# Reordering of weight-split, activation-split and matmul steps around the first RMS norm and the recurrent block's output projection

A Trainium2 kernel in raw Bass, reviewed for correctness before it was run.

## The reference

~~~python
import jax, jax.numpy as jnp
from jax import lax
import numpy as np
D_MODEL = 1024
BATCH = 1
SEQ = 1024
DEPTH = 2
DEC_BATCH = 8
DEC_SEQ = 4
PAST_LEN = 256
PAGE_SIZE = 128
N_A_LAYERS = DEPTH // 2
N_B_LAYERS = DEPTH - N_A_LAYERS
D_RNN = D_MODEL
N_LRU_BLOCKS = 8
LRU_BLOCK = D_RNN // N_LRU_BLOCKS
LRU_C = 8.0
CONV_A_WIDTH = 4
N_HEADS = 16
HEAD_DIM = D_MODEL // N_HEADS
D_FF = 3 * D_MODEL
CONV_F_WIDTH = 3
Q_BLOCK = 128
FORGET_BIAS_OFFSET = 3.0
RMS_EPS = 1e-6
kernel_name = "yoco_hawk_fox_convffn_step"
def rmsnorm(x, g):
    xf = x.astype(jnp.float32)
    y = xf * lax.rsqrt(jnp.mean(xf * xf, axis=-1, keepdims=True) + RMS_EPS)
    return (y * g.astype(jnp.float32)).astype(x.dtype)
def causal_dwconv(x, prev, w, b):
    width = w.shape[0]
    t = x.shape[1]
    xp = jnp.concatenate([prev.astype(x.dtype), x], axis=1)
    y = xp[:, 0:t] * w[0]
    for j in range(1, width):
        y = y + xp[:, j:j + t] * w[j]
    return y + b, xp[:, xp.shape[1] - (width - 1):]
def _lin_combine(c1, c2):
    a1, b1 = c1
    a2, b2 = c2
    return a1 * a2, a2 * b1 + b2
def linear_recurrence(a, b, h0):
    b = b.at[:, 0].add(a[:, 0] * h0)
    _, h = lax.associative_scan(_lin_combine, (a, b), axis=1)
    return h, h[:, -1]
def rglru_block(x, p, i, conv_prev, h_prev):
    bsz, t, _ = x.shape
    h = rmsnorm(x, p["norm_a_g"][i])
    proj = jnp.einsum("btd,de->bte", h, p["w_a_in"][i])
    gate_branch, rec = proj[..., :D_RNN], proj[..., D_RNN:]
    xc, conv_new = causal_dwconv(rec, conv_prev, p["conv_a_w"][i], p["conv_a_b"][i])
    gates = jnp.einsum("btnc,ncg->btng", xc.reshape(bsz, t, N_LRU_BLOCKS, LRU_BLOCK),
                       p["w_a_gate"][i]) + p["b_a_gate"][i]
    gates = jax.nn.sigmoid(gates.astype(jnp.float32))
    r = gates[..., :LRU_BLOCK].reshape(bsz, t, D_RNN)
    ig = gates[..., LRU_BLOCK:].reshape(bsz, t, D_RNN)
    log_a = LRU_C * r * jax.nn.log_sigmoid(p["lru_lambda"][i].astype(jnp.float32))
    a = jnp.exp(log_a)
    b = jnp.sqrt(-jnp.expm1(2.0 * log_a)) * ig * xc.astype(jnp.float32)
    hs, h_last = linear_recurrence(a, b, h_prev.astype(jnp.float32))
    y = hs.astype(x.dtype) * jax.nn.gelu(gate_branch, approximate=True)
    return x + jnp.einsum("btr,rd->btd", y, p["w_a_out"][i]), conv_new, h_last
def conv_ffn(x, p, l, prev):
    h = rmsnorm(x, p["norm_f_g"][l])
    proj = jnp.einsum("btd,de->bte", h, p["w_f_in"][l])
    gate, up = proj[..., :D_FF], proj[..., D_FF:]
    gate, conv_new = causal_dwconv(gate, prev, p["conv_f_w"][l], p["conv_f_b"][l])
    y = jax.nn.gelu(gate, approximate=True) * up
    return x + jnp.einsum("btf,fd->btd", y, p["w_f_out"][l]), conv_new
def shared_kv(x, p):
    bsz, t, _ = x.shape
    hd = N_HEADS * HEAD_DIM
    h = rmsnorm(x, p["norm_kv_g"])
    proj = jnp.einsum("btd,de->bte", h, p["w_kv"])
    k = proj[..., :hd].reshape(bsz, t, N_HEADS, HEAD_DIM)
    v = proj[..., hd:2 * hd].reshape(bsz, t, N_HEADS, HEAD_DIM)
    logf = jax.nn.log_sigmoid(proj[..., 2 * hd:].astype(jnp.float32) + p["b_forget"].astype(jnp.float32))
    return k, v, logf
def fox_attention(x, p, j, k, v, fk, fq, kpos, qpos):
    bsz, t, _ = x.shape
    h = rmsnorm(x, p["norm_b_g"][j])
    q = jnp.einsum("btd,de->bte", h, p["w_q"][j]).reshape(bsz, t, N_HEADS, HEAD_DIM)
    qb = min(Q_BLOCK, t)
    nqb = t // qb
    q_blocks = q.reshape(bsz, nqb, qb, N_HEADS, HEAD_DIM).transpose(1, 0, 2, 3, 4)
    fq_blocks = fq.reshape(bsz, nqb, qb, N_HEADS).transpose(1, 0, 3, 2)
    pos_blocks = qpos.reshape(nqb, qb)
    fk_t = jnp.swapaxes(fk, 1, 2)
    scale = HEAD_DIM ** -0.5
    def one_block(args):
        q_blk, fq_blk, pos_blk = args
        s = jnp.einsum("bqhd,bkhd->bhqk", q_blk, k, preferred_element_type=jnp.float32) * scale
        s = s + fq_blk[..., :, None] - fk_t[:, :, None, :]
        mask = kpos[None, :] <= pos_blk[:, None]
        s = jnp.where(mask, s, -jnp.inf)
        pr = jax.nn.softmax(s, axis=-1)
        return jnp.einsum("bhqk,bkhd->bqhd", pr.astype(v.dtype), v)
    o = lax.map(one_block, (q_blocks, fq_blocks, pos_blocks))
    o = o.transpose(1, 0, 2, 3, 4).reshape(bsz, t, N_HEADS * HEAD_DIM)
    return x + jnp.einsum("bte,ed->btd", o, p["w_o"][j])
def trunk(x, lru_h0, lru_conv0, ffn_conv0, past, p):
    lru_h_new, lru_conv_new, ffn_conv_new = [], [], []
    layer = 0
    for i in range(N_A_LAYERS):
        x, c_new, h_new = rglru_block(x, p, i, lru_conv0[i], lru_h0[i])
        x, f_new = conv_ffn(x, p, layer, ffn_conv0[layer])
        lru_h_new.append(h_new)
        lru_conv_new.append(c_new)
        ffn_conv_new.append(f_new)
        layer += 1
    k_new, v_new, logf_new = shared_kv(x, p)
    if past is None:
        k_all, v_all, logf_all = k_new, v_new, logf_new
    else:
        k_all = jnp.concatenate([past[0], k_new.astype(past[0].dtype)], axis=1)
        v_all = jnp.concatenate([past[1], v_new.astype(past[1].dtype)], axis=1)
        logf_all = jnp.concatenate([past[2].astype(jnp.float32), logf_new], axis=1)
    f_cum = jnp.cumsum(logf_all, axis=1)
    t = x.shape[1]
    tk = k_all.shape[1]
    kpos = jnp.arange(tk, dtype=jnp.int32)
    qpos = kpos[tk - t:]
    fq = f_cum[:, tk - t:]
    for j in range(N_B_LAYERS):
        x = fox_attention(x, p, j, k_all, v_all, f_cum, fq, kpos, qpos)
        x, f_new = conv_ffn(x, p, layer, ffn_conv0[layer])
        ffn_conv_new.append(f_new)
        layer += 1
    y = rmsnorm(x, p["norm_out_g"])
    return (y, k_new, v_new, logf_new, jnp.stack(lru_h_new, axis=0),
            jnp.stack(lru_conv_new, axis=0), jnp.stack(ffn_conv_new, axis=0))
def setup_inputs(seed: int = 0) -> dict:
    key = jax.random.key(seed)
    ks = jax.random.split(key, 32)
    f32 = jnp.float32
    def nrm(k, shape, scale=1.0):
        return jax.random.normal(k, shape, f32) * scale
    n_pages = PAST_LEN // PAGE_SIZE
    n_used = DEC_BATCH * n_pages
    n_phys = n_used + max(1, n_used // 4)
    hd = N_HEADS * HEAD_DIM
    page_table = jax.random.permutation(ks[0], n_phys)[:n_used].reshape(DEC_BATCH, n_pages).astype(jnp.int32)
    u = jax.random.uniform(ks[1], (N_A_LAYERS, D_RNN), f32, minval=0.9, maxval=0.999)
    s = u ** (1.0 / LRU_C)
    lru_lambda = jnp.log(s) - jnp.log1p(-s)
    return {
        "x_prompt": nrm(ks[2], (BATCH, SEQ, D_MODEL)),
        "x_sample": nrm(ks[3], (DEC_BATCH, DEC_SEQ, D_MODEL)),
        "cache_k": nrm(ks[4], (n_phys, PAGE_SIZE, N_HEADS, HEAD_DIM)),
        "cache_v": nrm(ks[5], (n_phys, PAGE_SIZE, N_HEADS, HEAD_DIM)),
        "cache_logf": jax.nn.log_sigmoid(FORGET_BIAS_OFFSET + nrm(ks[6], (n_phys, PAGE_SIZE, N_HEADS))),
        "state_lru_h": nrm(ks[7], (N_A_LAYERS, DEC_BATCH, D_RNN), 0.5),
        "state_lru_conv": nrm(ks[8], (N_A_LAYERS, DEC_BATCH, CONV_A_WIDTH - 1, D_RNN)),
        "state_ffn_conv": nrm(ks[9], (DEPTH, DEC_BATCH, CONV_F_WIDTH - 1, D_FF)),
        "page_table": page_table,
        "norm_a_g": 1.0 + nrm(ks[10], (N_A_LAYERS, D_MODEL), 0.05),
        "w_a_in": nrm(ks[11], (N_A_LAYERS, D_MODEL, 2 * D_RNN), D_MODEL ** -0.5),
        "conv_a_w": nrm(ks[12], (N_A_LAYERS, CONV_A_WIDTH, D_RNN), CONV_A_WIDTH ** -0.5),
        "conv_a_b": nrm(ks[13], (N_A_LAYERS, D_RNN), 0.01),
        "w_a_gate": nrm(ks[14], (N_A_LAYERS, N_LRU_BLOCKS, LRU_BLOCK, 2 * LRU_BLOCK), LRU_BLOCK ** -0.5),
        "b_a_gate": nrm(ks[15], (N_A_LAYERS, N_LRU_BLOCKS, 2 * LRU_BLOCK), 0.01),
        "lru_lambda": lru_lambda,
        "w_a_out": nrm(ks[16], (N_A_LAYERS, D_RNN, D_MODEL), D_RNN ** -0.5),
        "norm_f_g": 1.0 + nrm(ks[17], (DEPTH, D_MODEL), 0.05),
        "w_f_in": nrm(ks[18], (DEPTH, D_MODEL, 2 * D_FF), D_MODEL ** -0.5),
        "conv_f_w": nrm(ks[19], (DEPTH, CONV_F_WIDTH, D_FF), CONV_F_WIDTH ** -0.5),
        "conv_f_b": nrm(ks[20], (DEPTH, D_FF), 0.01),
        "w_f_out": nrm(ks[21], (DEPTH, D_FF, D_MODEL), D_FF ** -0.5),
        "norm_kv_g": 1.0 + nrm(ks[22], (D_MODEL,), 0.05),
        "w_kv": nrm(ks[23], (D_MODEL, 2 * hd + N_HEADS), D_MODEL ** -0.5),
        "b_forget": FORGET_BIAS_OFFSET + nrm(ks[24], (N_HEADS,), 0.5),
        "norm_b_g": 1.0 + nrm(ks[25], (N_B_LAYERS, D_MODEL), 0.05),
        "w_q": nrm(ks[26], (N_B_LAYERS, D_MODEL, hd), D_MODEL ** -0.5),
        "w_o": nrm(ks[27], (N_B_LAYERS, hd, D_MODEL), hd ** -0.5),
        "norm_out_g": 1.0 + nrm(ks[28], (D_MODEL,), 0.05),
    }
def reference(x_prompt, x_sample, cache_k, cache_v, cache_logf, state_lru_h, state_lru_conv,
              state_ffn_conv, page_table, norm_a_g, w_a_in, conv_a_w, conv_a_b, w_a_gate, b_a_gate,
              lru_lambda, w_a_out, norm_f_g, w_f_in, conv_f_w, conv_f_b, w_f_out, norm_kv_g, w_kv,
              b_forget, norm_b_g, w_q, w_o, norm_out_g):
    p = dict(norm_a_g=norm_a_g, w_a_in=w_a_in, conv_a_w=conv_a_w, conv_a_b=conv_a_b,
             w_a_gate=w_a_gate, b_a_gate=b_a_gate, lru_lambda=lru_lambda, w_a_out=w_a_out,
             norm_f_g=norm_f_g, w_f_in=w_f_in, conv_f_w=conv_f_w, conv_f_b=conv_f_b, w_f_out=w_f_out,
             norm_kv_g=norm_kv_g, w_kv=w_kv, b_forget=b_forget, norm_b_g=norm_b_g, w_q=w_q, w_o=w_o,
             norm_out_g=norm_out_g)
    bsz = x_prompt.shape[0]
    h0 = jnp.zeros((N_A_LAYERS, bsz, D_RNN), jnp.float32)
    c0 = jnp.zeros((N_A_LAYERS, bsz, CONV_A_WIDTH - 1, D_RNN), x_prompt.dtype)
    f0 = jnp.zeros((DEPTH, bsz, CONV_F_WIDTH - 1, D_FF), x_prompt.dtype)
    (y_prompt, k_prompt, v_prompt, logf_prompt, lru_h_prompt, lru_conv_prompt,
     ffn_conv_prompt) = trunk(x_prompt, h0, c0, f0, None, p)
    dec_batch = x_sample.shape[0]
    past_len = page_table.shape[1] * cache_k.shape[1]
    k_past = cache_k[page_table].reshape(dec_batch, past_len, N_HEADS, HEAD_DIM)
    v_past = cache_v[page_table].reshape(dec_batch, past_len, N_HEADS, HEAD_DIM)
    logf_past = cache_logf[page_table].reshape(dec_batch, past_len, N_HEADS)
    (y_sample, k_sample, v_sample, logf_sample, lru_h_sample, lru_conv_sample,
     ffn_conv_sample) = trunk(x_sample, state_lru_h, state_lru_conv, state_ffn_conv,
                              (k_past, v_past, logf_past), p)
    return (y_prompt, y_sample, k_prompt, v_prompt, logf_prompt, lru_h_prompt, lru_conv_prompt,
            ffn_conv_prompt, k_sample, v_sample, logf_sample, lru_h_sample, lru_conv_sample,
            ffn_conv_sample)
_drawn_inputs = setup_inputs
def setup_inputs(seed=0):
    import zlib
    import numpy as np
    out = dict(_drawn_inputs(seed))
    spreads = {}
    factors = {'b_a_gate': 8.0, 'conv_f_b': 7.586, 'norm_b_g': 5.232}
    for name, (base, spread) in spreads.items():
        noise = np.random.default_rng([zlib.crc32(name.encode()), seed]).standard_normal(out[name].shape)
        drawn = base * np.exp(spread * noise) if base else spread * noise
        out[name] = __import__('jax').numpy.asarray(drawn.astype(out[name].dtype))
    for name, factor in factors.items():
        out[name] = (out[name] * factor).astype(out[name].dtype)
    return out
~~~

## The kernel before

This version passed the check below.

Parts that the change does not touch are left out, as marked.

~~~python
from contextlib import ExitStack
import numpy as np
import concourse.bass as bass
from concourse import mybir
F32 = mybir.dt.float32
F32R = mybir.dt.float32r
BF16 = mybir.dt.bfloat16
I32 = mybir.dt.int32
ALU = mybir.AluOpType
ACT = mybir.ActivationFunctionType
P = 128
D = 1024
KT = D // P
SEQ = 1024
DB, DS = 8, 4
NS = DB * DS
T = SEQ + NS
CH = T // 3
TAIL = SEQ - 2 * CH
NH, HD = 16, 64
NHP = NH // 2
PAST, PAGE = 256, 128
NPG = PAST // PAGE
DF = 3 * D
FT = 6
FSTEPS = DF // P // FT
FJ = 2 * FT + KT
NQB = SEQ // P
WA, WF = 4, 3
EPS = 1e-6
NEG = -3.0e38
SCALE = HD ** -0.5
DK = PAST + NS
YCHUNKS = [(0, 384), (384, 768), (768, 1056)]
B_CONSTS = 6 + DB * NPG
UNITS = 1 + 2 * NQB
# ... lines 37 to 41 left out
J_FG = J_F0 + FSTEPS * FJ
J_QKV = J_FG + 1
J_O = J_QKV + 3 * NHP
EARLY = 5
HK = KT // 2
J_LATE = J_O + EARLY
J_F1 = J_LATE + KT
J_END = J_F1 + FSTEPS * FJ
BLOCKS = [7, 6, 1, 0, 5, 4, 3, 2]
UNIT_OF = [None] + [(h, i) for h in range(2) for i in BLOCKS]
HI_SLOTS = [1, 6, 13]
LO_SLOTS = [2, 7, 14]
Q_SLOT, K_SLOT = 11, 15
STEPS = [4, 3, 2, 4, 5, 4, 3, 4, 3, 4, 3, 5, 4, 4, 3, 4, 3, 5, 5]
CHUNKS = [(r, ch) for r in range(3) for ch in ((2, 1, 0) if r == 2 else (0, 1, 2))]
LAST_STEPS = [0, 0, 0] + 14 * [4] + [2, 2]
LAST_HI = [3, 6, 9, 12, 15]
LAST_LO = {4: 1, 7: 2, 10: 3, 13: 4, 16: 5}
YO_HOME = {4: 1, 5: 2, 6: 0, 7: 3}
PVS = 1 + NQB
GLO = 32
def hybrid_step_kernel(nc, ins, outs):
    ctx = ExitStack()
    with ctx:
# ... lines 66 to 74 left out
        def sem(name):
            return ctx.enter_context(nc.semaphore(name))
        o_x7 = end[0] + 4 * (KT - 1) * T
        X = at("X", [P, KT, T], F32, region(KT * T))
        o_x = region(2 * KT * T)
        end_x = o_x + 8 * KT * T
        XH = at("XH", [P, KT, T], F32R, o_x)
        XL = at("XL", [P, KT, T], F32R, o_x + 4 * KT * T)
        RES = at("RES", [P, KT, T], F32, o_x)
        o_y = region(2 * KT * T)
        end_y = o_y + 8 * KT * T
        YH = at("YH", [P, KT, T], F32R, o_y)
        YL = at("YL", [P, KT, T], F32R, o_y + 4 * KT * T)
        WR = at("WR", [P, 2, KT * P], F32, region(2 * KT * P))
        WH = at("WH", [P, 2, KT * P], F32R, region(2 * KT * P))
        WL = at("WL", [P, 2, KT * P], F32R, region(2 * KT * P))
        RS = at("RS", [P, T], F32, region(T))
        o_u = region(2 * T)
        U = at("U", [P, 2, T], F32, o_u)
# ... lines 94 to 104 left out
        RW = SEQ + WA - 1 + DB * (DS + WA - 1)
        CW = RW - (WA - 1)
# ... lines 107 to 109 left out
        GR = at("GR", [P, 2, T], F32, o); o += 8 * T
        GI = at("GI", [P, 2, T], F32, o); o += 8 * T
        TM = at("TM", [P, 2, T], F32, o); o += 8 * T
        XCH = at("XCH", [P, T], F32R, o); o += 4 * T
        XCL = at("XCL", [P, T], F32R, o); o += 4 * T
        GWH = at("GWH", [P, KT, 2 * P], F32R, o); o += 8 * KT * P
        GWL = at("GWL", [P, KT, 2 * P], F32R, o); o += 8 * KT * P
        assert o <= end_x
        GWR = at("GWR", [P, KT, 2 * P], F32, o_xc)
        SQ = [GR[:, 0, :], GR[:, 1, :], GI[:, 0, :], GI[:, 1, :], TM[:, 0, :], TM[:, 1, :], U[:, 0, :], U[:, 1, :]]
# ... lines 120 to 127 left out
        FYH = at("FYH", [P, FT, T], F32R, o_y)
        FYL = at("FYL", [P, FT, T], F32R, o_y + 4 * FT * T)
        GW = SEQ + WF - 1 + DB * (DS + WF - 1)
        FW = GW - (WF - 1)
# ... lines 132 to 140 left out
        QS = at("QS", [P, T], F32, o); o += 4 * T
        KS = at("KS", [P, T], F32, o); o += 4 * T
        QHL, KHH, KLL = [], [], []
# ... lines 144 to 150 left out
        YO = at("YO", [P, HK, 2, T], F32R, o_y)
        VV = at("VV", [P, NQB, 4, HD], F32R, o); o += 8 * SEQ
        SB = at("SB", [P, 2, SEQ], F32, o); o += 8 * SEQ
        o_p = o
        PTH = [at("PTH", [P, NQB, 2, P], F32R, o_p), at("PTH_odd", [P, NQB // 2, 2, P], F32R, o_u)]
        PTL = [at("PTL", [P, NQB, 2, P], F32R, o_p + 8 * SEQ),
               at("PTL_odd", [P, NQB // 2, 2, P], F32R, o_u + 4 * SEQ)]
        VS = at("VS", [P, T], F32, o_p + 12 * SEQ)
        o += 12 * SEQ + 4 * T
        NF = at("NF", [P, SEQ], F32, o); o += 4 * SEQ
        DFc = at("DFc", [P, DK], F32, o); o += 4 * DK
        SEL = at("SEL", [P, 2 * NS], F32, o); o += 8 * NS
        QD = at("QD", [P, DB, 2, DS], F32, o); o += 8 * NS
        assert o <= end_y
        CC = at("CC", [P, DB, PAST], F32, o_u)
        QXd = at("QXd", [P, DB, DB * 2 * DS + 2 * DS], F32, o_c)
        QX = QXd[:, :, :].rearrange("p a b -> p (a b)")[:, 0:2 * NS * DB].rearrange("p (b c) -> p b c", b=DB)
        DM = at("DM", [2 * NS, DK], F32, o_c + 4 * 576)
        VN = at("VN", [NS, P], F32, o_p + 8 * SEQ)
        PTN = at("PTN", [NS, 2 * NS], F32, o_p + 8 * SEQ + 4 * P)
        PTXd = [at(f"PTX{g}", [P, DB, 2 * NS + 2 * DS], F32, o_p + 4 * SEQ + 8 * NS * DB * g) for g in range(NPG)]
        PTX = [y[:, :, :].rearrange("p a b -> p (a b)")[:, 0:2 * NS * DB].rearrange("p (b c) -> p b c", b=DB)
# ... lines 173 to 175 left out
        CN = at("CN", [NS, DK], F32, o_p + 8 * DK)
        LP = at("LP", [P, NPG, DB, NH], F32, o_p + 12 * DK)
        LNX = at("LNX", [NS, DB, NH], F32, o_p + 12 * DK + 4 * 256)
# ... lines 179 to 187 left out
        psum = ctx.enter_context(nc.psum_tensor("psum", [P, 8, 512], F32))
# ... lines 189 to 195 left out
        HALF = [slice(0, HD), slice(HD, P)]
# ... lines 197 to 294 left out
        def gate_rows(lo):
            w = WH[:, J_FG % 2, 0:KT * (GLO + NH)].rearrange("p (k m) -> p k m", m=GLO + NH)
            return w[:, :, lo:lo + NH]
        def hi_weights(act, first, per=0, step=0):
            first, per, step = fixed(first, per, step)
            if first >= J_END:
# ... lines 301 to 310 left out
            nc.scalar.activation(WH[:, par, 0:n], WR[:, par, 0:n], ACT.Copy).then_inc(w_hi, 1)
        def lo_weights(dve, first, per=0, step=0):
            first, per, step = fixed(first, per, step)
            if first >= J_END:
# ... lines 315 to 332 left out
        def job(pe, first, per, step, xh, xl, nk=KT, before_k=None, after_k=None, m=P, freed=None):
# ... lines 334 to 336 left out
            for k in range(nk):
# ... lines 338 to 340 left out
                if k == nk - 1:
                    mm.then_inc(job_done, 1)
                elif freed is not None:
                    mm.then_inc(freed, 1)
                if after_k:
# ... lines 346 to 348 left out
        def split_hi(act, p, d, ready, value, gain=None, split=True):
            act.wait_ge(ready, value)
            if split and gain is None:
                nc.scalar.activation(XH[:, d, :], X[:, d, :], ACT.Copy).then_inc(x_hi, 1)
            elif split:
                nc.scalar.activation(XH[:, d, :], X[:, d, :], ACT.Identity,
                                     scale=gains[:, gain, d:d + 1]).then_inc(x_hi, 1)
# ... lines 356 to 374 left out
        PIECES = [(6, 0, 512), (7, 512, SEQ), (6, SEQ, T)]
# ... lines 376 to 410 left out
        def _(sp):
# ... lines 412 to 501 left out
            def pair(c, t):
# ... lines 503 to 537 left out
                if c == NHP - 2:
                    load_weights(sp, o_weights(J_O), J_O)
                elif not last:
                    load_weights(sp, ins["wqkv"][hp + 2, 0], J_QKV + 3 * c + 6, 6, t)
                if not last:
# ... lines 543 to 607 left out
                    pool.wait_ge(df_mm, 1)
                else:
                    wait_apart(pool, pv_done, PVS * c - 1 + 2 * PVS * t, zero_seen)
                for g in range(NPG):
                    nc.gpsimd.memset(PTX[g], 0.0).then_inc(ptx_zero, 1)
                for r in (4, 5, 6):
                    if J_QKV + 3 * c + r < J_O:
                        gain(J_QKV + 3 * c + r, 6, t)
            over_pairs(pair)
            sum_squares(pool, 3)
            pool.wait_ge(job_done, J_F1)
            nc.gpsimd.memset(GB[:, 0:WF - 1], 0.0).then_inc(f_pad, 1)
        @block.scalar
        def _(act):
            act.wait_ge(a_pad, 1)
            nc.scalar.activation(rcol[:, 9:10], rcol[:, 10:11], ACT.Sqrt).then_inc(root_ready, 1)
            act.wait_ge(gain_ld, 16)
            for d in range(KT):
                act.wait_ge(x_ld[d], 16)
                nc.scalar.activation(YH[:, d, :], X[:, d, :], ACT.Identity,
                                     scale=gains[:, 0, d:d + 1]).then_inc(x_hi, 1)
                nc.scalar.activation(SQ[d], X[:, d, :], ACT.Square).then_inc(sq_done, 1)
                if d < 2:
                    hi_weights(act, d)
            act.wait_ge(gw_ld, 16)
            nc.scalar.activation(GWH[:, :, :], GWR[:, :, :], ACT.Copy).then_inc(gw_hi, 1)
            act.wait_ge(ones_ld, 48)
            for func, n in ((ACT.Exp, 1), (ACT.Ln, 2)):
                act.wait_ge(lam_step, n)
                nc.scalar.activation(clam[:, :, 0], clam[:, :, 0], func,
                                     bias=(0.0 if func == ACT.Exp else cvec[:, 1:2])).then_inc(lam_step, 1)
            nc.scalar.activation(rcol[:, 11:12], rcol[:, 10:11], ACT.Sqrt).then_inc(root_ready, 1)
            act.wait_ge(col_done, 1)
            nc.scalar.activation(rcol[:, 0:8], psum[:, 6, 0:8], ACT.Sqrt, bias=cvec[:, 0:1]).then_inc(root_ready, 1)
            nc.scalar.activation(rcol[0:NS, 8:9], psum[0:NS, 6, 8:9], ACT.Sqrt,
                                 bias=cvec[0:NS, 0:1]).then_inc(root_ready, 1)
            act.wait_ge(rs_t, 2)
            nc.scalar.activation(RS[:, 512:SEQ], psum[:, 6, :], ACT.Copy).then_inc(rs_act, 1)
            def conv_hi(n):
                act.wait_ge(xc_done, 2 * (n + 1))
                wait(act, gate_mm, 3 * n)
                nc.scalar.activation(XCH[:, :], XC[:, n % 2, 0:T], ACT.Copy).then_inc(xc_hi, 1)
            def gate_sigmoids(n, between=None):
                if n >= 2:
                    act.wait_ge(scan_done, n - 1)
                for c in range(3):
                    if between and c:
                        between(c)
                    act.wait_ge(gate_mm, 3 * n + c + 1)
                    for bank, out, bias in ((6, GR, 5), (7, GI, 6)):
                        nc.scalar.activation(out[:, n % 2, c * CH:(c + 1) * CH], psum[:, bank, 0:CH],
                                             ACT.Sigmoid, bias=apar[:, n, bias:bias + 1]).then_inc(gate_rd, 1)
            def gate_tanh(n):
                act.wait_ge(gate_rd, 6 * (n + 1))
                act.wait_ge(lam_step, 5)
                nc.scalar.activation(TM[:, n % 2, :], GR[:, n % 2, :], ACT.Tanh,
                                     scale=clam[:, n, 1:2]).then_inc(tanh_done, 1)
            def gate_exp(n):
                nc.scalar.activation(GR[:, n % 2, :], GR[:, n % 2, :], ACT.Exp,
                                     scale=clam[:, n, 0:1]).then_inc(a0_done, 1)
            def coefficients(n, weights=None):
                act.wait_ge(mm2_done, n + 1)
                nc.scalar.activation(GR[:, n % 2, :], GR[:, n % 2, :], ACT.Sqrt,
                                     scale=-1.0).then_inc(root_done, 1)
                if weights is not None:
                    hi_weights(act, weights)
                nc.scalar.activation(TM[:, n % 2, 0:SEQ], TM[:, n % 2, 0:SEQ], ACT.Identity,
                                     bias=cvec[:, 1:2], scale=-1.0).then_inc(a_done, 1)
                nc.scalar.activation(aS[:, n, :, 1:], TM[:, n % 2, SEQ:T].rearrange("p (b r) -> p b r", r=DS),
                                     ACT.Identity, bias=cvec[:, 1:2], scale=-1.0).then_inc(a_done, 1)
            def branch(n):
                act.wait_ge(acc_read, branch_job(n) + 1)
                nc.scalar.activation(U[:, n % 2, :], U[:, n % 2, :], ACT.Gelu_apprx_tanh).then_inc(br_gelu, 1)
                if 0 < n < KT - 1:
                    nc.scalar.activation(rcol[:, 11:12], rcol[:, 10:11], ACT.Sigmoid)
            def y_split_hi(n):
                if n < KT - 1:
                    act.wait_ge(x_free, n + 1)
                else:
                    act.wait_ge(job_done, J_AOUT)
                act.wait_ge(y_done, 2 * (n + 1))
                nc.scalar.activation(YH[:, n, :], X[:, n, :], ACT.Copy).then_inc(y_hi, 1)
            hi_weights(act, 2)
            hi_weights(act, 3)
            conv_hi(0)
            gate_sigmoids(0)
            conv_hi(1)
            gate_tanh(0)
            gate_exp(0)
            hi_weights(act, branch_job(0) + 2)
            gate_sigmoids(1)
            hi_weights(act, rec_job(2) + 2)
            coefficients(0)
            branch(0)
            for n in range(1, KT - 1):
                if n > 1:
                    gate_sigmoids(n)
                gate_tanh(n)
                if n > 1:
                    hi_weights(act, rec_job(n + 1) + 2)
                gate_exp(n)
                conv_hi(n + 1)
                coefficients(n, branch_job(n) + 2)
                branch(n)
            for n in range(2):
                y_split_hi(n)
            gate_sigmoids(KT - 1, lambda c: y_split_hi(c + 1))
            y_split_hi(4)
            gate_tanh(KT - 1)
            gate_exp(KT - 1)
            y_split_hi(5)
            y_split_hi(6)
            hi_weights(act, J_AOUT + 1)
            coefficients(KT - 1)
            branch(KT - 1)
            y_split_hi(KT - 1)
            act.wait_ge(a_rows, 2 * KT)
            for d in range(KT):
                hi_weights(act, J_AOUT + d + 2)
                split_hi(act, 1, d, acc_read, J_AOUT + d + 1, gain=1)
            root(act, 1)
# ... lines 729 to 731 left out
            def ffn(L, step, last):
# ... lines 733 to 735 left out
                for j in range(FJ):
                    f = j // 2
                    F = L * FSTEPS * FT + f + FT * step
                    hi_weights(act, first + j + 2, FJ, step)
                    if j < 2 * FT and j % 2 == 0:
                        act.wait_ge(f_c3, 2 * F + 2)
# ... lines 742 to 749 left out
                        if f + 1 < FT:
                            conv_rows(f + 1)
                    elif j < 2 * FT:
                        act.wait_ge(h_done, F + 1)
                        nc.scalar.activation(FYH[:, f, :], U[:, f % 2, :], ACT.Copy).then_inc(h_hi, 1)
                    elif last and j < FJ - 1 + (L == 0):
                        d = j - 2 * FT
                        if L == 1 and d == 0:
# ... lines 758 to 766 left out
            root(act, 2)
            hi_weights(act, J_FG + 2)
            act.wait_ge(fg_step, 2)
            nc.scalar.activation(VS[0:NH, :], VS[0:NH, :], ACT.Exp).then_inc(fg_act, 1)
            act.wait_ge(fg_act, 1)
            nc.scalar.activation(VS[0:NH, :], VS[0:NH, :], ACT.Ln, bias=cvec[0:NH, 1:2]).then_inc(fg_act, 1)
            hi_weights(act, J_FG + 3)
            hi_weights(act, J_FG + 4)
            def queries_hi(c, t, h):
                act.wait_ge(acc_read, J_QKV + 3 * c + 1 + 6 * t)
# ... lines 777 to 793 left out
            def pair(c, t):
# ... lines 795 to 800 left out
                for v in range(UNITS + 3):
# ... lines 802 to 813 left out
                    if c == NHP - 1 and v == UNITS + 1:
                        act.wait_ge(s_read, UNITS * NHP)
                        act.wait_ge(k_out, 16 * NHP)
                        o_split_hi(6)
                        hi_weights(act, J_LATE + 1)
                    if v == Q_SLOT and c < NHP - 1:
                        queries_hi(c + 1, t, 0)
# ... lines 821 to 836 left out
                    if v == 1:
# ... lines 838 to 845 left out
                        turned.then_inc(pt_hi, 1)
                    elif 2 <= v <= UNITS:
                        act.wait_ge(t_done, u0 + v)
                        if v >= 4 and v % 2 == 0:
# ... lines 850 to 861 left out
                    if v in HI_SLOTS and c < NHP - 1:
                        hi_weights(act, *jq(4 + HI_SLOTS.index(v)))
                    if c == NHP - 1 and v == 1:
                        o_split_hi(HK - 1)
                    if c == NHP - 1 and v in LAST_HI:
                        hi_weights(act, J_O + 1 + LAST_HI.index(v))
                    if c == NHP - 1 and v == 13:
                        act.wait_ge(o_read, NQB * HK + NQB)
# ... lines 870 to 880 left out
            for d in range(KT):
                hi_weights(act, J_LATE + d + 2)
                split_hi(act, 3, d, acc_read, J_LATE + d + 1, gain=4)
            root(act, 3)
# ... lines 885 to 904 left out
        def _(pe):
# ... lines 906 to 926 left out
                        pe.wait_ge(w_ready, J + 1)
                    if J == 0 or k < KT - 2:
                        k_step(k, J, J, YH, YL, KT)
            pe.wait_ge(x_lo, KT)
            k_step(KT - 1, 0, 0, YH, YL, KT).then_inc(job_done, 1)
            pe.wait_ge(ones_ld, 48)
            pe.wait_ge(sq_acc, KT - 1)
            for i in range(9):
                m = min(P, T - P * i)
                mm = nc.tensor.matmul(psum[0:m, 6, i:i + 1], SQ[0][:, P * i:P * i + m], ones[:, 0:1],
                                      start=(i == 0), stop=(i == 8), skip_group_check=True)
            mm.then_inc(col_done, 1)
            k_step(KT - 2, 1, 1, YH, YL, KT)
            pe.wait_ge(rc_ready, 1)
            for i in range(8):
                mm = nc.tensor.transpose(psum[:, 7 - i // 4, P * (i % 4):P * (i % 4 + 1)],
                                         rcol[:, i:i + 1].to_broadcast([P, P]), ident[:, :])
                if i % 4 == 3:
                    mm.then_inc(rs_t, 1)
            nc.tensor.transpose(psum[:, 2, CH:CH + NS], rcol[0:NS, 8:9].to_broadcast([NS, P]),
                                ident[0:NS, 0:NS]).then_inc(rs_t, 1)
            k_step(KT - 1, 1, 1, YH, YL, KT).then_inc(job_done, 1)
            for J in range(2, J_AOUT):
                n = J // 2 - 1 if J == 2 else (J - 1) // 2
                last = J == J_AOUT - 1
                def between(k):
                    first = 5 if J in (2, 5) else 4
                    if (J == 2 or J % 2) and first <= k < first + 3:
                        gate_chunk(n, k - first)
                job(pe, J, 0, 0, YH, YL, after_k=between, freed=x_free if last else None)
            for J in (J_AOUT, J_AOUT + 1):
                pe.wait_ge(w_ready, J + 1)
                pe.wait_ge(acc_read, J - 1)
                for k in range(KT - 1):
                    if J == J_AOUT:
                        pe.wait_ge(y_lo, k + 1)
                    elif k == KT // 2:
                        pe.wait_ge(y_lo, KT)
                        k_step(KT - 1, J_AOUT % 2, J_AOUT % 2, YH, YL, KT).then_inc(job_done, 1)
                    k_step(k, J % 2, J % 2, YH, YL, KT)
            k_step(KT - 1, (J_AOUT + 1) % 2, (J_AOUT + 1) % 2, YH, YL, KT).then_inc(job_done, 1)
            for J in range(J_AOUT + 2, J_F0):
                job(pe, J, 0, 0, YH, YL)
            def ffn(L, step, head=False, tail=False):
                first = (J_F0, J_F1)[L]
                for j in range(2 * FT):
                    job(pe, first + j, FJ, step, XH, XL,
                        before_k=stream_ready(1 + 2 * L) if head and j == 0 else None)
                    if head and j == 0:
                        mean_square(pe, 1 + 2 * L)
                for d in range(KT - (L == 1 and tail)):
                    hidden = (lambda k: pe.wait_ge(h_lo, L * FSTEPS * FT + k + 1 + FT * step)) if d == 0 else None
                    job(pe, first + 2 * FT + d, FJ, step, FYH, FYL, nk=FT, before_k=hidden)
            def ffn_layer(L):
                ffn(L, 0, head=True)
                for step in range(1, FSTEPS - 1):
                    ffn(L, step)
                ffn(L, FSTEPS - 1, tail=True)
            ffn_layer(0)
            pe.wait_ge(w_ready, J_FG + 1)
            pe.wait_ge(acc_read, J_FG - 1)
            for k in range(KT):
                stream_ready(2)(k)
                w = WH[:, J_FG % 2, k * (GLO + NH):(k + 1) * (GLO + NH)]
                for y, part in ((XH, 0), (XL, 1)):
                    for ch in range(3):
                        mm = nc.tensor.matmul(psum[0:GLO + NH, ch, 0:CH], w, y[:, k, ch * CH:(ch + 1) * CH],
                                              start=(k == 0 and part == 0), stop=(k == KT - 1 and part == 1),
                                              skip_group_check=True)
            mm.then_inc(job_done, 1)
            mean_square(pe, 2)
            job(pe, J_QKV, 0, 0, XH, XL)
            job(pe, J_QKV + 1, 0, 0, XH, XL)
# ... lines 1000 to 1015 left out
            def pair(c, t):
                u0, last = UNITS * c + 2 * UNITS * t, c == NHP - 1
                steps = [(n, k) for n in range(3 * EARLY if last else len(CHUNKS)) for k in range(HK if last else KT)]
                def bank_free(n):
                    if n < 2:
                        pe.wait_ge(acc_read, J_QKV + 3 * (c + 1) + 6 * t)
                    elif n % 3 == 1:
                        pe.wait_ge(acc_read, J_QKV + 3 * (c + 1) + n // 3 + 6 * t)
                    else:
# ... lines 1025 to 1128 left out
                def product(d):
# ... lines 1130 to 1132 left out
                    if d == 1:
                        pe.wait_ge(o_half, PVS * c + 1 + 2 * PVS * t)
                    elif c or d:
                        pe.wait_ge(o_read, NQB * c + d - 1 + 2 * NQB * t)
                    for y, part in ((pt_buf(PTH, c, d), 0), (pt_buf(PTL, c, d), 1)):
# ... lines 1138 to 1147 left out
                for v in range(UNITS + 2):
# ... lines 1149 to 1154 left out
                    if v == 2:
                        decode_product()
                    elif v >= 4 and v % 2 == 0:
                        product((v - 4) // 2)
                    if 1 <= v <= UNITS:
# ... lines 1160 to 1216 left out
                    if k == FT - 1:
                        mm.then_inc(y_mm, 1)
                    if c == 2 and k == 1:
                        y_spread(0)
                    if c > 0 and k == FT - 2:
                        y_columns(c - 1)
            y_spread(1)
            y_columns(2)
            y_spread(2)
        @block.vector
        def _(dve):
            for d in range(KT):
                dve.wait_ge(x_hi, d + 1)
                nc.vector.scalar_tensor_tensor(YL[:, d, :], X[:, d, :], gains[:, 0, d:d + 1],
                                               YH[:, d, :].bitcast(F32), ALU.mult, ALU.subtract).then_inc(x_lo, 1)
                if d < 2:
                    lo_weights(dve, d)
                if d > 0:
                    dve.wait_ge(sq_done, d + 1)
                    wait(dve, sq_acc, d - 1)
                    nc.vector.tensor_tensor(SQ[0], SQ[0], SQ[d], ALU.add).then_inc(sq_acc, 1)
                if d == KT - 2:
                    dve.wait_ge(const_ld, 64)
                    nc.vector.scalar_tensor_tensor(clam[:, :, 0], apar[:, :, 7], -1.0, apar[:, :, 7],
                                                   ALU.mult, ALU.min).then_inc(lam_step, 1)
            dve.wait_ge(gw_hi, 1)
            nc.vector.tensor_tensor(GWL[:, :, :], GWR[:, :, :], GWH[:, :, :].bitcast(F32),
                                    ALU.subtract).then_inc(gw_lo, 1)
            dve.wait_ge(lam_step, 3)
            nc.vector.scalar_tensor_tensor(clam[:, :, 1], apar[:, :, 7], 0.0, clam[:, :, 0],
                                           ALU.min, ALU.subtract).then_inc(lam_step, 1)
            dve.wait_ge(lam_step, 4)
            nc.vector.tensor_scalar(clam[:, :, 0], clam[:, :, 1], 8.0, None, ALU.mult)
            nc.vector.tensor_scalar(clam[:, :, 1], clam[:, :, 1], -4.0, None, ALU.mult).then_inc(lam_step, 1)
            dve.wait_ge(root_ready, 4)
            nc.vector.reciprocal(rcol[:, 0:9], rcol[:, 0:9]).then_inc(rc_ready, 1)
            dve.wait_ge(rs_t, 1)
            nc.vector.tensor_copy(RS[:, 0:512], psum[:, 7, :]).then_inc(rs_dve, 1)
            dve.wait_ge(rs_t, 3)
            nc.vector.tensor_copy(RS[:, SEQ:T], psum[:, 2, CH:CH + NS]).then_inc(rs_dve, 1)
            dve.wait_ge(rs_act, 1)
            dve.wait_ge(rs_dve, 2)
            def rec_in(n):
                J, b = rec_job(n), n % 2
                dve.wait_ge(job_done, J + 1)
                if n >= 2:
                    dve.wait_ge(a_rows, 2 * (n - 1))
                scaled_in(dve, J % 2, RB[:, b, :], WA - 1, DS + WA - 1).then_inc(acc_read, 1)
                lo_weights(dve, J + 2)
            def conv(n):
                b = n % 2
                if n == 0:
                    dve.wait_ge(a_pad, 3)
                    dve.wait_ge(gw_lo, 1)
                if n >= 2:
                    dve.wait_ge(ix_done, n - 1)
                dve.wait_ge(a_win, n + 1)
                dve.wait_ge(acc_read, rec_job(n) + 1)
                nc.vector.tensor_scalar(XC[:, b, 0:CW], RB[:, b, 3:RW], apar[:, n, 3:4], apar[:, n, 4:5],
                                        ALU.mult, ALU.add).then_inc(a_conv, 1)
                for s in (2, 1):
                    dve.wait_ge(a_conv, 3 * n + 3 - s)
                    nc.vector.scalar_tensor_tensor(XC[:, b, 0:CW], RB[:, b, s:s + CW], apar[:, n, s:s + 1],
                                                   XC[:, b, 0:CW], ALU.mult, ALU.add).then_inc(a_conv, 1)
                dve.wait_ge(a_conv, 3 * n + 3)
                nc.vector.scalar_tensor_tensor(XC[:, b, 0:SEQ], RB[:, b, 0:SEQ], apar[:, n, 0:1],
                                               XC[:, b, 0:SEQ], ALU.mult, ALU.add).then_inc(xc_done, 1)
                nc.vector.scalar_tensor_tensor(
                    XC[:, b, SEQ:T].rearrange("p (b r) -> p b r", r=DS),
                    windows(RB[:, b, :], SEQ + 3, DS + 3)[:, :, 0:DS], apar[:, n, 0:1],
                    windows(XC[:, b, :], SEQ + 3, DS + 3)[:, :, 0:DS],
                    ALU.mult, ALU.add).then_inc(xc_done, 1)
            def conv_lo(n):
                dve.wait_ge(xc_hi, n + 1)
                nc.vector.tensor_tensor(XCL[:, :], XC[:, n % 2, 0:T], XCH[:, :].bitcast(F32),
                                        ALU.subtract).then_inc(xc_lo, 1)
            def complement(n):
                dve.wait_ge(tanh_done, n + 1)
                dve.wait_ge(a0_done, n + 1)
                nc.vector.scalar_tensor_tensor(TM[:, n % 2, :], GR[:, n % 2, :], 1.0, TM[:, n % 2, :],
                                               ALU.add, ALU.mult).then_inc(m_done, 1)
            def minus_square(n):
                dve.wait_ge(m_done, n + 1)
                nc.vector.scalar_tensor_tensor(GR[:, n % 2, :], TM[:, n % 2, :], 2.0, TM[:, n % 2, :],
                                               ALU.subtract, ALU.mult).then_inc(mm2_done, 1)
# ... lines 1302 to 1305 left out
            def branch_scaled(n):
                J = branch_job(n)
                dve.wait_ge(job_done, J + 1)
                scaled(dve, J % 2, U[:, n % 2, :]).then_inc(acc_read, 1)
            def branch_in(n):
                branch_scaled(n)
                lo_weights(dve, branch_job(n) + 2)
            def state(n):
                b = n % 2
# ... lines 1315 to 1329 left out
            def branch_y(n):
# ... lines 1331 to 1334 left out
                nc.vector.tensor_tensor(X[:, n, SEQ:T].rearrange("p (b r) -> p b r", r=DS),
                                        U[:, b, SEQ:T].rearrange("p (b r) -> p b r", r=DS),
                                        bS[:, n, :, 1:], ALU.mult).then_inc(y_done, 1)
            def y_split_lo(n):
                dve.wait_ge(y_hi, n + 1)
                nc.vector.tensor_tensor(YL[:, n, :], X[:, n, :], YH[:, n, :].bitcast(F32),
                                        ALU.subtract).then_inc(y_lo, 1)
            rec_in(0)
            conv(0)
            rec_in(1)
            conv_lo(0)
            conv(1)
            conv_lo(1)
            complement(0)
            minus_square(0)
            i_times_xc(0)
            branch_in(0)
            rec_in(2)
            conv(2)
            state(0)
            branch_y(0)
            for n in range(1, KT - 1):
                if n > 1:
                    rec_in(n + 1)
                    conv(n + 1)
                complement(n)
                minus_square(n)
                conv_lo(n + 1)
                i_times_xc(n)
                branch_in(n)
                state(n)
                branch_y(n)
            for n in range(5):
                y_split_lo(n)
            i_times_xc(KT - 1)
            branch_scaled(KT - 1)
            complement(KT - 1)
            minus_square(KT - 1)
            y_split_lo(5)
            y_split_lo(6)
            lo_weights(dve, J_AOUT + 1)
            state(KT - 1)
            branch_y(KT - 1)
            y_split_lo(KT - 1)
            for d in range(KT):
                J = J_AOUT + d
                dve.wait_ge(job_done, J + 1)
                dve.wait_ge(x_ld[d], 32)
                nc.vector.tensor_tensor(thirds(X[:, d, :]), acc(J % 2), thirds(X[:, d, :]),
                                        ALU.add).then_inc(acc_read, 1)
                lo_weights(dve, J + 2)
                split_lo(dve, 1, d, gain=1)
            inverse(dve, 1)
            def ffn(L, step, last):
                first = (J_F0, J_F1)[L]
                def y_add(d):
                    dve.wait_ge(sq_done, KT * 4 + d + 1)
                    if d >= 2:
                        dve.wait_ge(sq_sum, 7 * 3 + d - 1)
                    nc.vector.tensor_tensor(RS[:, :], RS[:, :], square_to(d), ALU.add).then_inc(sq_sum, 1)
                def hidden_lo(f):
                    dve.wait_ge(h_hi, L * FSTEPS * FT + f + 1 + FT * step)
                    nc.vector.tensor_tensor(FYL[:, f, :], U[:, f % 2, :], FYH[:, f, :].bitcast(F32),
                                            ALU.subtract).then_inc(h_lo, 1)
                for j in range(FJ - (last and L == 1)):
                    J, slot, f = first + j + FJ * step, (first + j) % 2, j // 2
                    F = L * FSTEPS * FT + f + FT * step
                    dve.wait_ge(job_done, J + 1)
                    if j < 2 * FT and j % 2 == 0:
                        wait(dve, f_rows, 2 * F)
                        scaled_in(dve, slot, GB, WF - 1, DS + WF - 1).then_inc(acc_read, 1)
                        if f > 0:
                            hidden_lo(f - 1)
                        lo_weights(dve, first + j + 2, FJ, step)
                        c = f % 2
                        dve.wait_ge(f_pad, L + 1)
# ... lines 1411 to 1420 left out
                        nc.vector.scalar_tensor_tensor(
# ... lines 1422 to 1424 left out
                            ALU.mult, ALU.add).then_inc(f_c3, 1)
                    elif j < 2 * FT:
                        wait(dve, h_lo, F - 1)
                        scaled(dve, slot, U[:, f % 2, :]).then_inc(acc_read, 1)
                        lo_weights(dve, first + j + 2, FJ, step)
                        dve.wait_ge(f_gelu, F + 1)
                        dve.wait_ge(acc_read, J + 1)
# ... lines 1432 to 1435 left out
                    else:
                        d = j - 2 * FT
                        nc.vector.tensor_tensor(thirds(X[:, d, :]), acc(slot), thirds(X[:, d, :]),
                                                ALU.add).then_inc(acc_read, 1)
                        lo_weights(dve, first + j + 2, FJ, step)
                        if last and L == 0:
                            split_lo(dve, 2, d)
# ... lines 1443 to 1452 left out
            inverse(dve, 2)
            lo_weights(dve, J_FG + 2)
            dve.wait_ge(job_done, J_FG + 1)
            zf, lf = KS[0:NH, :], VS[0:NH, :]
# ... lines 1457 to 1474 left out
            scaled(dve, J_QKV % 2, QS[:, :]).then_inc(acc_read, 1)
            lo_weights(dve, J_FG + 3)
            nc.vector.memset(QXd[:, :, :], 0.0).then_inc(qx_zero, 1)
            nc.vector.memset(QD[:, :, :, :], 0.0).then_inc(qx_zero, 1)
            dve.wait_ge(job_done, J_QKV + 2)
            dve.wait_ge(nf_out, 16)
            scaled(dve, (J_QKV + 1) % 2, KS[:, :]).then_inc(acc_read, 1)
            lo_weights(dve, J_FG + 4)
            dve.wait_ge(lnt, 1)
            nc.vector.tensor_copy(LNX[:, :, :], psum[0:NS, 7, 0:NH].unsqueeze(1).to_broadcast([NS, DB, NH])
# ... lines 1485 to 1531 left out
            def pair(c, t):
# ... lines 1533 to 1563 left out
                def inserted_last(v):
# ... lines 1565 to 1570 left out
                    if v in LAST_LO:
                        lo_weights(dve, J_O + LAST_LO[v])
                    if v == 14:
                        o_split_lo(HK)
# ... lines 1575 to 1578 left out
                def inserted(v):
# ... lines 1580 to 1583 left out
                    if v in LO_SLOTS:
                        lo_weights(dve, J_QKV + 3 * c + 4 + LO_SLOTS.index(v), 6, t)
                    if v in (3, 5, 8):
                        chunk_in(c, t, (3, 5, 8).index(v), QS)
# ... lines 1588 to 1645 left out
            o_split_lo(KT - 1)
            lo_weights(dve, J_LATE + 1)
            for d in range(KT):
                dve.wait_ge(job_done, J_LATE + d + 1)
                if d < KT - EARLY:
                    dve.wait_ge(r_ld[d], 16)
                nc.vector.tensor_tensor(thirds(X[:, d, :]), acc((J_LATE + d) % 2), thirds(residual(d)),
                                        ALU.add).then_inc(acc_read, 1)
                lo_weights(dve, J_LATE + d + 2)
                for e in ([2 * d - 6, 2 * d - 5] if d in (3, 4) else [d - 1] if d > 4 else []):
                    split_lo(dve, 3, e, gain=4)
# ... lines 1657 to 1698 left out
def _constants():
# ... lines 1700 to 1715 left out
    return {
        "ones": np.full((P, P), 1.0 / D, f), "ident": np.eye(P, dtype=f),
        "cvec": np.tile(np.array([[EPS, 1.0]], f), (P, 1)),
# ... lines 1719 to 1728 left out
def kernel(x_prompt, x_sample, cache_k, cache_v, cache_logf, state_lru_h, state_lru_conv, state_ffn_conv,
# ... lines 1730 to 1777 left out
    ins = {n: nc.dram_tensor(f"in_{n}", v.shape, mybir.dt.from_np(v.dtype), kind="ExternalInput").ap()
           for n, v in arrays.items()}
    ins["nf"] = nc.dram_tensor("nf_scratch", (NH, SEQ), F32).ap()
    ins["xs"] = nc.dram_tensor("x_scratch", (KT, P, T), F32).ap()
    outs = {n: nc.dram_tensor(f"out_{n}", s, F32, kind="ExternalOutput").ap() for n, s in out_shapes.items()}
# ... lines 1783 to 1801 left out
~~~

## The change

The change fills idle slots at two handovers of the recurrent layer. The high and low float32r halves of job 2's weights are now made while the tensor engine transposes the reciprocal root-mean-square columns, so the next projection's weights are ready sooner. At the output projection, the last contraction step of the first job is issued one step later inside the second job. The low half of hidden column 5 is produced while the vector engine would otherwise wait before `minus_square`.

~~~diff
--- before.py
+++ after.py
@@ -640,8 +640,9 @@
             act.wait_ge(col_done, 1)
             nc.scalar.activation(rcol[:, 0:8], psum[:, 6, 0:8], ACT.Sqrt, bias=cvec[:, 0:1]).then_inc(root_ready, 1)
             nc.scalar.activation(rcol[0:NS, 8:9], psum[0:NS, 6, 8:9], ACT.Sqrt,
                                  bias=cvec[0:NS, 0:1]).then_inc(root_ready, 1)
+            hi_weights(act, 2)
             act.wait_ge(rs_t, 2)
             nc.scalar.activation(RS[:, 512:SEQ], psum[:, 6, :], ACT.Copy).then_inc(rs_act, 1)
             def conv_hi(n):
                 act.wait_ge(xc_done, 2 * (n + 1))
@@ -686,9 +687,8 @@
                 else:
                     act.wait_ge(job_done, J_AOUT)
                 act.wait_ge(y_done, 2 * (n + 1))
                 nc.scalar.activation(YH[:, n, :], X[:, n, :], ACT.Copy).then_inc(y_hi, 1)
-            hi_weights(act, 2)
             hi_weights(act, 3)
             conv_hi(0)
             gate_sigmoids(0)
             conv_hi(1)
@@ -959,9 +959,9 @@
                 pe.wait_ge(acc_read, J - 1)
                 for k in range(KT - 1):
                     if J == J_AOUT:
                         pe.wait_ge(y_lo, k + 1)
-                    elif k == KT // 2:
+                    elif k == KT // 2 + 1:
                         pe.wait_ge(y_lo, KT)
                         k_step(KT - 1, J_AOUT % 2, J_AOUT % 2, YH, YL, KT).then_inc(job_done, 1)
                     k_step(k, J % 2, J % 2, YH, YL, KT)
             k_step(KT - 1, (J_AOUT + 1) % 2, (J_AOUT + 1) % 2, YH, YL, KT).then_inc(job_done, 1)
@@ -1249,8 +1249,9 @@
             nc.vector.tensor_scalar(clam[:, :, 0], clam[:, :, 1], 8.0, None, ALU.mult)
             nc.vector.tensor_scalar(clam[:, :, 1], clam[:, :, 1], -4.0, None, ALU.mult).then_inc(lam_step, 1)
             dve.wait_ge(root_ready, 4)
             nc.vector.reciprocal(rcol[:, 0:9], rcol[:, 0:9]).then_inc(rc_ready, 1)
+            lo_weights(dve, 2)
             dve.wait_ge(rs_t, 1)
             nc.vector.tensor_copy(RS[:, 0:512], psum[:, 7, :]).then_inc(rs_dve, 1)
             dve.wait_ge(rs_t, 3)
             nc.vector.tensor_copy(RS[:, SEQ:T], psum[:, 2, CH:CH + NS]).then_inc(rs_dve, 1)
@@ -1261,9 +1262,10 @@
                 dve.wait_ge(job_done, J + 1)
                 if n >= 2:
                     dve.wait_ge(a_rows, 2 * (n - 1))
                 scaled_in(dve, J % 2, RB[:, b, :], WA - 1, DS + WA - 1).then_inc(acc_read, 1)
-                lo_weights(dve, J + 2)
+                if n > 0:
+                    lo_weights(dve, J + 2)
             def conv(n):
                 b = n % 2
                 if n == 0:
                     dve.wait_ge(a_pad, 3)
@@ -1368,10 +1370,10 @@
                 y_split_lo(n)
             i_times_xc(KT - 1)
             branch_scaled(KT - 1)
             complement(KT - 1)
+            y_split_lo(5)
             minus_square(KT - 1)
-            y_split_lo(5)
             y_split_lo(6)
             lo_weights(dve, J_AOUT + 1)
             state(KT - 1)
             branch_y(KT - 1)
~~~

## The check

The check is the build for the chip, then a run in the instruction-level simulator with its race detector on. The run must end, and the outputs must be finite and agree with the reference within bounds. The ways it can end:

A. it passes
B. a data race: two accesses to the same memory (SBUF, PSUM or DRAM) that nothing orders, a PSUM bank conflict among them
C. a semaphore race: a wait that different increments can meet, or an increment or clear that is not ordered with a wait and can change what the wait sees
D. deadlock or hang: instructions wait on each other for ever, whether the build finds the cycle, the simulator stops, or the run times out
E. NaN or inf turns up in an output or on the way
F. wrong values: finite, but they differ from the reference by more than the check allows
G. a read of memory that was never written or still holds another tile's data, or an access out of bounds
H. the build refuses the kernel: no space, an operand or instruction that the hardware rules do not allow, or a check of the builder such as low-precision accumulation
I. the chip stops the program with an error

## The review, before the run

**Weight split for job 2 (riskiest, because the SP load order is not shown).**

- ACT now runs `hi_weights(act, 2)` after the two `Sqrt` instructions on `rcol` and before `act.wait_ge(rs_t, 2)`. DVE runs `lo_weights(dve, 2)` right after the reciprocal that raises `rc_ready`.
- WH/WL slot 0 was last read by job 0. PE issues `k_step(KT - 1, 0, 0, ...).then_inc(job_done, 1)` before the column sums that raise `col_done`, and ACT has already passed `act.wait_ge(col_done, 1)`. Slot 0 is therefore free by program order and semaphore. DVE's overwrite of WL follows ACT's `w_hi` increment and inherits the same order.
- Possible cycle: DVE waits for the third `w_hi`. ACT needs job 0 done and WR slot 0 reloaded. PE needs `rc_ready`, which DVE raises before it blocks. PE's transposes wait on neither `rs_dve` nor `rs_act`. No edge leads back to DVE.
- The reload of WR slot 0 needs the split of job 0, done at `d == 0`. It would hang only if SP issued that load behind something that needs `acc_read` 1 or RS. `a_rows` and `a_win` count by two and by one per trip. DMA completions count by 16, so those row copies are compute work and do not sit in the SP stream. This is the place that deserves the least trust.

**Counts.** High splits stay in order 0, 1, 2, 3, 4, 5. Low splits are 0 and 1 in the `d` loop, 2 after the reciprocal, and 3 in `rec_in(1)`. The guard `if n > 0` removes exactly the old call for 2, so `w_hi` and `w_ready` keep one increment per job in the same order.

**Job 2 starting early.** `w_ready` 3 can now arrive before the accumulator of job 0 is read. The open-coded jobs `J_AOUT`, `J_AOUT + 1` and `J_FG` wait on both `w_ready` and `acc_read, J - 1`. The helper's own waits are not shown. However, the passing version already calls `lo_weights(dve, J_FG + 2)` before the gate accumulator of the same parity is read. The helper must therefore wait on `acc_read` as well, and banks 0 to 2 are safe.

**RS banks.** DVE reads bank 7 after `rs_t` 1 and bank 2 after `rs_t` 3. ACT reads bank 6 after `rs_t` 2. The gate matmuls that reuse banks 6 and 7 need the first convolution, which follows `rs_act` and `rs_dve` in DVE order. A later RS copy breaks nothing.

**PE order at the output projection.** `k == KT // 2 + 1` is 5, inside `range(KT - 1)` = 0..6, so the finishing step still runs once.

- Job `J_AOUT + 1` does k = 0..4, then job `J_AOUT` does k = 7, then k = 5, 6, 7. Each job still sums all eight steps.
- The two jobs accumulate in different bank triples. By the Trainium skill's PSUM page, the clear at a group's start covers only the bank it writes, so neither open group loses its partial sum.
- `job_done` still rises for `J_AOUT` first. The `y_lo` 7 needed for k up to 6 was waited on during `J_AOUT`. `y_lo` 8 depends only on ACT, DVE and already finished jobs.

**DVE order for column 5.** `y_split_lo(5)` now sits between `complement(KT - 1)` and `minus_square(KT - 1)`.

- It waits for `y_hi` 6. ACT produces that after `gate_exp(KT - 1)` and before `coefficients(KT - 1)`, which is the instruction that waits for `mm2_done`. There is no cycle.
- `x_free` is satisfied, because `branch_scaled(KT - 1)` has already waited for job 15 to finish.
- YL column 5 has no remaining reader from job 15, for the same reason. `y_lo` still rises for 5, then 6, then 7.
- TM and GR are untouched by the split, and `minus_square` keeps its wait on `m_done`.

**Numerics, shapes and uninitialised reads.** Operands and shapes are identical. The order within each accumulator is also unchanged, so results should match the previous version.

A 94%, B 1%, C 1%, D 3%, E 0%, F 1%, G 0%, H 0%, I 0%

Forecast: A

## The result

The version passed the check.

## An earlier try

An earlier version of this change deadlocked:

~~~text
DeadlockException: Deadlock detected!
simulate(): machine quiescent with 20 timeline(s) still parked — deadlock:
  core 0 I-165: parked on SemWait { wait: SyncWait { sync_type: semaphore, id: 116, ant_name: Some("w_ready"), wait_mode: sem_ge_imm, wait_value: Some(5), wait_reg: None }, receive_overhead_ns: 0 }
  core 0 I-1904: parked on SemWait { wait: SyncWait { sync_type: semaphore, id: 118, ant_name: Some("acc_read"), wait_mode: sem_ge_imm, wait_value: Some(4), wait_reg: None }, receive_overhead_ns: 35 }
  core 0 I-1905: parked on DeviceAcquire { device: Engine { engine: Pool, component: WAIT_STAGE }, role: OTHER, parts: DeviceParts { mask: 65535, mode: 0 } }
  core 0 I-1907: parked on DeviceAcquire { device: Engine { engine: Pool, component: WAIT_STAGE }, role: OTHER, parts: DeviceParts { mask: 65535, mode: 0 } }
  core 0 I-1909: parked on DeviceAcquire { device: Engine { engine: Pool, component: WAIT_STAGE }, role: OTHER, parts: DeviceParts { mask: 65535, mode: 0 } }
  core 0 I-1910: parked on DeviceAcquire { device: Engine { engine: Pool, component: WAIT_STAGE }, role: OTHER, parts: DeviceParts { mask: 65535, mode: 0 } }
[cut]
~~~

From that version to this one:

~~~diff
--- before.py
+++ after.py
@@ -944,19 +944,19 @@
                 if i % 4 == 3:
                     mm.then_inc(rs_t, 1)
             nc.tensor.transpose(psum[:, 2, CH:CH + NS], rcol[0:NS, 8:9].to_broadcast([NS, P]),
                                 ident[0:NS, 0:NS]).then_inc(rs_t, 1)
             k_step(KT - 1, 1, 1, YH, YL, KT).then_inc(job_done, 1)
             for J in range(2, J_AOUT):
                 n = J // 2 - 1 if J == 2 else (J - 1) // 2
                 last = J == J_AOUT - 1
                 def between(k):
-                    first = 6 if J == 2 else 5 if J == 5 else 4
+                    first = 5 if J in (2, 5) else 4
                     if (J == 2 or J % 2) and first <= k < first + 3:
                         gate_chunk(n, k - first)
                 job(pe, J, 0, 0, YH, YL, after_k=between, freed=x_free if last else None)
             for J in (J_AOUT, J_AOUT + 1):
                 pe.wait_ge(w_ready, J + 1)
                 pe.wait_ge(acc_read, J - 1)
                 for k in range(KT - 1):
                     if J == J_AOUT:
                         pe.wait_ge(y_lo, k + 1)
~~~

## Which parts matter

Each of these was run through the same check:

- the change without its part at lines 644 to 644 (from `act.wait_ge(rs_t, 2)`) of the kernel before: deadlocked ("DeadlockException: Deadlock detected! / simulate(): machine quiescent with 25 timeline(s) still parked — deadlock: /   core 0 I-163: parked on SemWait { wait: SyncWait { sync_type: semaphore, id: 116, ant_name: Some("w_ready"), wait_mode: sem_ge_imm, wait_value: Some(4), wait_reg: None }, receive_overhead_ns: 0 }")
- the change without its part at lines 690 to 690 (from `hi_weights(act, 2)`) of the kernel before: failed with a data race ("RaceCondition: Single-core race (core 0) / WRITE(WH_56) without proper synchronization with prior op READ(WH_56) which is DVE instruction #24, but this WRITE is only synchronized with DVE instructions through #23. / Prior Instruction I-22743 : DVE TensorTensor wait:S[w_hi]>=3 out=[dt.float32r@WL_57_set:[[2048, 128], [1, 1024]]] in=[dt.float32@WR_55_set:[[2048, 128], [1, 1024]], dt.float32@WH_56_set:[[2048, 128], [1, 1024]]] op=AluOpType.subtract  update:S[w_ready]++1")
- the change without its part at lines 963 to 963 (from `elif k == KT // 2:`) of the kernel before: passed the check

## Why

The version holds because job 2's weights are still split exactly once, in the same order, at a point where slot 0 is free. The other two moves change neither a count nor a sum.

**High half of job 2.** ACT runs `hi_weights(act, 2)` after `act.wait_ge(col_done, 1)`. PE raises `col_done` after `k_step(KT - 1, 0, 0, YH, YL, KT).then_inc(job_done, 1)`, so job 0 has finished with slot 0. PE's transposes wait on `rc_ready`, which DVE raises before it reaches `lo_weights(dve, 2)`. In the code shown, ACT's split needs PE work that comes before those transposes (`col_done`), so no visible cycle passes through that DVE wait.

Two runs show that the call must be moved, not dropped or doubled.

- With neither high split of job 2 present, the run deadlocked with a wait for `w_ready` 4.
  - A likely path: ACT's split of job 3 raises `w_hi` to 3, which lets DVE's `lo_weights(dve, 2)` pass on the wrong increment.
  - DVE then reaches `rec_in(1)`, whose low split needs `w_hi` 4. In DVE order this stands before `conv_lo(0)`.
  - ACT's next high split, `hi_weights(act, branch_job(0) + 2)`, stands after `gate_sigmoids(0)`. That waits for gate matmuls, whose low operand `conv_lo(0)` produces.
- With the old call kept as well, the run failed with a race: "WRITE(WH_56) without proper synchronization with prior op READ(WH_56)". The prior operation is a DVE subtract waiting on `S[w_hi]>=3`, the count for job 2. The second write of the slot has nothing ordering it behind that read.

**Low half of job 2.** The call after the reciprocal and the guard `if n > 0` are a pair, so `w_ready` still rises once per job. Neither was left out in a run.

**Gate chunks.** The earlier try differed only in `first = 6 if J == 2`. The test `first <= k < first + 3` then asks for k = 6, 7 and 8, while `job` runs k = 0 to 7. Only two of the three chunks for n = 0 were issued.

- In ACT order, `gate_sigmoids(0)` stands before `conv_hi(1)` and before `hi_weights(act, branch_job(0) + 2)`. Its last trip waits for `gate_mm` 3.
- In PE order, the next chunks belong to n = 1. Their operand needs `conv_hi(1)`, which is behind that wait.
- DVE stops at `conv_lo(1)`, with `acc_read` at 2.

This agrees with the parked waits for `w_ready` 5 and `acc_read` 4. With `first = 5` the chunks fall at k = 5, 6 and 7.

**Output projection.** Moving the last step of job `J_AOUT` to `k == KT // 2 + 1` gives k = 5, inside `range(KT - 1)`, so it runs once. The run without this part also passed, so it is a choice of schedule.

**Column 5.** `y_split_lo(5)` waits for `y_hi` 6. ACT issues that split before `coefficients(KT - 1)`, the step that waits for `mm2_done`. Had ACT issued it after, moving the split ahead of `minus_square` would have closed a cycle. This move was not run alone.

**Not settled.** The bodies of `hi_weights`, `lo_weights`, `job` and `gate_chunk` are mostly left out, so their waits are inferred from counts and tool text. No run shows whether any move saves time.

## On a chip

Nothing shown was run on a chip, so the gain in time is open. The VectorE page of the Trainium skill says a same-engine read straight after a write can be stale without a semaphore. As far as the code and the tool text show, the moved DVE steps add no such pair without a wait: the weight split touches neither `rcol` nor `RS`, and the column 5 split touches neither `TM` nor `GR`. With the low split gone from `rec_in(0)`, `conv(0)` reads `RB` straight after `rec_in(0)` writes it, but it waits for `acc_read` first.

## The review in hindsight

The forecast was right. The deciding step was the count: the review listed the high splits as 0 to 5 in order and noted that "The guard `if n > 0` removes exactly the old call for 2". The runs with one half of the ACT move left out confirm that the count of high splits matters: one deadlocks, the other races. The DVE pair of call and guard was not run apart.

It placed its least trust in the hidden reload of WR slot 0 and argued from the semaphore counts that the row copies do not sit in the SP stream, so that the load is not held behind `acc_read` or RS. The pass agrees with that, though the SP code stays unseen. Its claim that the helper `job` waits on `acc_read` was drawn from an older call, `lo_weights(dve, J_FG + 2)`, and is a reasonable inference but remains unseen.

It checked that k = 5 lies inside `range(KT - 1)` for the output projection. The same range check, applied to `first`, would have exposed the earlier try without a run. It also placed ACT's split of column 5 before `coefficients(KT - 1)`, which rules out a cycle that the DVE reorder could have made.

No real flaw stands out.

## What to carry to other kernels

When a producer step moves across a wait, check that its old call and its new call are swapped one for one. Here a dropped call hung, most likely because the count stayed one increment short and a later consumer's wait was never met. A doubled call raced, because nothing ordered the second write behind the first read.

When work is placed inside a loop by an index window, check that the whole window fits the loop's range. A window starting at 6 with three steps in a loop of eight lost one step and parked the whole machine.
